# A change to a kernel

A Trainium2 kernel in raw Bass. Each change is traced through the code before it is run; then its result is given, and at the end why.

## The inputs

From the reference program:

~~~python
D_MODEL = 1024
BATCH = 1
SEQ = 1024
DEPTH = 1
DEC_BATCH = 8
DEC_SEQ = 8
PAST_LEN = 2048
PAGE_SIZE = 128
HEAD_DIM = 64
N_RWKV_HEADS = 8
RWKV_WIDTH = N_RWKV_HEADS * HEAD_DIM
N_Q_HEADS = 8
N_KV_HEADS = 2
GROUP = N_Q_HEADS // N_KV_HEADS
ATT_WIDTH = N_Q_HEADS * HEAD_DIM
KV_WIDTH = N_KV_HEADS * HEAD_DIM
MIX_WIDTH = RWKV_WIDTH + ATT_WIDTH
DECAY_LORA = 64
AAA_LORA = 64
GATE_LORA = 128
RWKV_COLS = 3 * RWKV_WIDTH + DECAY_LORA + AAA_LORA + GATE_LORA
IN_COLS = RWKV_COLS + ATT_WIDTH + 2 * KV_WIDTH
RWKV_SPLITS = (RWKV_WIDTH, 2 * RWKV_WIDTH, 3 * RWKV_WIDTH,
               3 * RWKV_WIDTH + DECAY_LORA, 3 * RWKV_WIDTH + DECAY_LORA + AAA_LORA)
WINDOW = 128
ROPE_THETA = 500000.0
ROPE_DIM = HEAD_DIM // 4
D_FF = 2816
N_ADA = 9
NORM_EPS = 1e-5
LNX_EPS = 64e-5
NEG_INF = -1e30
kernel_name = 'hymba_rwkv7_swa_sink_macaron_adaln_step'
~~~

The reference program's inputs, by name, type and shape:

~~~text
x_prompt: float32 [1, 1024, 1024]
x_sample: float32 [8, 8, 1024]
c_prompt: float32 [1, 1024]
c_sample: float32 [8, 1024]
state_wkv: float32 [1, 8, 8, 64, 64]
state_shift: float32 [1, 8, 1792]
cache_k: float32 [1, 8, 128, 2, 64]
cache_v: float32 [1, 8, 128, 2, 64]
w_ada: float32 [1, 1024, 9216]
b_ada: float32 [1, 9216]
norm_ffn1: float32 [1, 1024]
ffn1_w_gu: float32 [1, 1024, 5632]
ffn1_w_down: float32 [1, 2816, 1024]
norm_mix: float32 [1, 1024]
w_in: float32 [1, 1024, 2560]
mu_shift: float32 [1, 1792]
rwkv_w0: float32 [1, 512]
rwkv_w2: float32 [1, 64, 512]
rwkv_a0: float32 [1, 512]
rwkv_a2: float32 [1, 64, 512]
rwkv_g2: float32 [1, 128, 512]
rwkv_k_k: float32 [1, 512]
rwkv_k_a: float32 [1, 512]
rwkv_r_k: float32 [1, 8, 64]
ln_x_w: float32 [1, 512]
ln_x_b: float32 [1, 512]
attn_sinks: float32 [1, 8]
w_out: float32 [1, 1024, 1024]
norm_ffn2: float32 [1, 1024]
ffn2_w_gu: float32 [1, 1024, 5632]
ffn2_w_down: float32 [1, 2816, 1024]
norm_final: float32 [1024]
~~~

## The kernel

This version passes the check below. Parts that the changes do not touch are left out, as marked.

~~~python
from contextlib import ExitStack
import numpy as np
import concourse.bass as bass
from concourse import mybir
F32 = mybir.dt.float32
F32R = mybir.dt.float32r
ALU = mybir.AluOpType
ACT = mybir.ActivationFunctionType
AX = mybir.AxisListType
P = 128
D = 1024
KD = D // P
NP_TOK = 1024
NSEQ = 8
TSEQ = 8
NS_TOK = NSEQ * TSEQ
T = NP_TOK + NS_TOK
D_FF = 2816
# ... lines 19 to 29 left out
NT = len(TILES)
# ... lines 31 to 36 left out
    at, out = 0, {}
# ... lines 38 to 44 left out
KB = 1024
TB = T * 4
CONST_AT = BASE
X_AT = BASE + 17 * KB
HH_AT = X_AT + KD * TB
HL_AT = HH_AT + KD * TB
WT_AT = HL_AT + KD * TB
ACT_AT = WT_AT + 64 * KB
TMP_AT = ACT_AT + 4 * TB
END = 229368
SLOT = 1472
# ... lines 56 to 60 left out
def make_constants():
# ... lines 62 to 73 left out
    before, upto = lo[:, None] < lc[None, :], lo[:, None] <= lc[None, :]
# ... lines 75 to 90 left out
    row = 2 * np.arange(PAIRS)[:, None] + (p // HD)[None, :]
# ... lines 92 to 119 left out
class Core:
    def __init__(self, nc, dram, ctx):
        self.nc, self.dram, self.ctx = nc, dram, ctx
        self.phase_sems = []
        self.psum = [ctx.enter_context(nc.psum_tensor(f"bank{i}", [P, 512], F32)) for i in range(8)]
# ... lines 125 to 152 left out
        self.mx, self.neg_mx, self.sums, self.es = ([small[:, 16 * j + 4 * i:16 * j + 4 * i + 4] for j in range(2)] for i in range(4))
# ... lines 154 to 156 left out
    def at(self, name, off, shape, dt=F32):
        assert off % 4 == 0 and off + 4 * int(np.prod(shape[1:])) <= END, name
        return self.nc.alloc_sbuf_tensor_at(name, shape, dt, offset=off)
    def c(self, name):
        a, n = CONST_COL[name]
        return self.const[:, a:a + n]
    def sem(self, name):
        sem = self.nc.alloc_semaphore(name)
        self.phase_sems.append(sem)
        return sem
# ... lines 167 to 180 left out
class Ada:
    def __init__(self, k, name, buffers, bank):
        self.k, self.bank = k, k.psum[bank]
        self.buffers = [k.at(f"{name}{j}", at, [P, 2, D]) for j, at in enumerate(buffers)]
        self.loaded = [k.sem(f"{name}_loaded{j}") for j in range(len(buffers))]
        self.used, self.rows, self.turned, self.added = (k.sem(f"{name}_{n}") for n in ("used", "rows", "turned", "added"))
        self.sems = (*self.loaded, self.used, self.rows, self.turned, self.added)
        self.view = k.dram["w_ada"][0].rearrange("(q k p) (i n) -> q p i k n", p=P, k=2, n=D)
# ... lines 189 to 199 left out
    def turn(self, pe, n, out):
        pe.wait_ge(self.rows, n + 1)
        for h in range(2):
            ins = pe.transpose(out[:, P * h:P * h + P], self.k.mod_rows[:, P * h:P * h + P], self.k.c("ident"))
        ins.then_inc(self.turned, 1)
# ... lines 205 to 207 left out
    def add(self, dve, n, i, out):
        k = self.k
        at = slice(KD * i, KD * i + KD) if isinstance(i, int) else bass.ds(KD * i, KD)
# ... lines 211 to 224 left out
class Norm:
    def __init__(self, k, name, i_shift, bank, sq_at, t_at, root_at):
        self.k, self.i_shift = k, i_shift
        self.bank = k.psum[bank:bank + NT]
        self.sq = [k.at(f"{name}_sq{j}", sq_at + 4 * SLOT * j, [P, KD // 2, TW]) for j in range(2)]
        self.t = [k.at(f"{name}_t{j}", t_at + SLOT * j, [P, TW]) for j in range(4)]
        self.ts = k.at(f"{name}_ts", t_at + 4 * SLOT, [P, KD, NS_TOK])
        self.root = [k.at(f"{name}_root{t}", root_at + 384 * t, [P, TW // 4]) for t in range(NT)]
        (self.sq_done, self.sq_used, self.root_done, self.inv_done, self.spread_mm, self.t_done, self.hi_done,
         self.lo_even, self.lo_odd, self.samples_done) = (
            k.sem(f"{name}_{n}") for n in ("sq_done", "sq_used", "root_done", "inv_done", "spread_mm", "t_done",
                                           "hi_done", "lo_even", "lo_odd", "samples_done"))
# ... lines 237 to 239 left out
    def squares(self, act, t, j, after=None):
# ... lines 241 to 245 left out
        act.activation(self.sq[j][:, :, 0:n], self.k.x[:, 4 * j:4 * j + 4, a:a + n], ACT.Square).then_inc(self.sq_done, 1)
    def means(self, pe, t):
        w = TILES[t][1] // 4
        for c in range(KD):
            if c % 4 == 0:
                pe.wait_ge(self.sq_done, 2 * t + c // 4 + 1)
# ... lines 252 to 256 left out
    def roots(self, act, t):
        w = TILES[t][1] // 4
        act.wait_ge(self.sq_used, 2 * t + 2)
        act.activation(self.root[t][:, 0:w], self.bank[t][:, 384:384 + w], ACT.Sqrt, bias=self.k.c("eps")).then_inc(self.root_done, 1)
    def inverse(self, dve, t):
        w = TILES[t][1] // 4
        dve.wait_ge(self.root_done, t + 1)
        dve.reciprocal(self.root[t][:, 0:w], self.root[t][:, 0:w]).then_inc(self.inv_done, 1)
    def spread(self, pe, t):
        w = TILES[t][1] // 4
        pe.wait_ge(self.inv_done, t + 1)
# ... lines 268 to 271 left out
    def step(self, dve, t, c):
# ... lines 273 to 275 left out
        if v >= 4:
            if c % 2:
                dve.wait_ge(self.lo_odd, (v - 3) // 2)
            else:
                dve.drain()
# ... lines 281 to 286 left out
    def scaled(self, dve, t, inverse_next):
        for c in range(KD):
            self.step(dve, t, c)
            if c == 4 and inverse_next:
                self.inverse(dve, t + 1)
        if t == NT - 1:
            self.samples(dve)
    def low(self, dve, t, c, done):
        a, n = self.spans(t)
        dve.wait_ge(self.hi_done, KD * t + c + 1)
        dve.scalar_tensor_tensor(self.k.hl[:, c, a:a + n], self.t[c % 4][:, 0:n], self.k.mod(self.i_shift, c),
                                 self.k.hh[:, c, a:a + n].bitcast(F32), ALU.add, ALU.subtract).then_inc(done, 1)
# ... lines 299 to 315 left out
    def samples(self, dve):
# ... lines 317 to 322 left out
        dve.drain()
        dve.tensor_tensor(ts4, ts4, over(self.i_shift + 1), ALU.mult)
        dve.drain()
        dve.tensor_tensor(ts4, ts4, over(self.i_shift), ALU.add)
        dve.drain()
        dve.tensor_copy(k.hh[:, :, NP_TOK:T], self.ts[:])
        dve.drain()
        dve.tensor_tensor(k.hl[:, :, NP_TOK:T], self.ts[:], k.hh[:, :, NP_TOK:T].bitcast(F32), ALU.subtract
                          ).then_inc(self.samples_done, 1)
    def ready(self, eng, t):
        eng.wait_ge(self.hi_done, KD * (t + 1))
        eng.wait_ge(self.lo_even, KD // 2 * (t + 1))
        eng.wait_ge(self.lo_odd, KD // 2 * (t + 1))
        if t == NT - 1:
            eng.wait_ge(self.samples_done, 1)
    def act(self, act):
        for t in range(NT):
            for j in range(2):
                self.squares(act, t, j)
            if t == 0:
                self.roots(act, 0)
            else:
                self.highs(act, t - 1, True)
        self.highs(act, NT - 1, False)
# ... lines 347 to 355 left out
def three_passes(pe, out, pairs):
    last = len(pairs) - 1
    for n, (wh, wl, rh, rl) in enumerate(pairs):
        pe.matmul(out, wh, rh, start=(n == 0), stop=False)
        pe.matmul(out, wh, rl, start=False, stop=False)
        ins = pe.matmul(out, wl, rh, start=False, stop=(n == last))
    return ins
def add_gated(dve, k, i_gate, c, tile, bank, scratch):
# ... lines 364 to 370 left out
    ins = dve.scalar_tensor_tensor(x[:, a:a + np_], bank[:, 0:np_], gate[:, 0:1], x[:, a:a + np_], ALU.mult, ALU.add)
    if np_ < n:
        ins = dve.tensor_tensor(per_seq(scratch), per_seq(bank[:, np_:n]), over_tokens(gate[:, 1:9]), ALU.mult)
        dve.drain()
        dve.tensor_tensor(x[:, NP_TOK:T], x[:, NP_TOK:T], scratch, ALU.add)
    return ins
class Inputs:
    NX = NP_TOK // P + 1
    def __init__(self, k, norm, ada):
        self.k, self.norm, self.ada, self.turned = k, norm, ada, k.psum[7][:, 256:512]
        self.x_in = [k.at(f"x_in{j}", WT_AT + 24 * KB + 4096 * j, [P, D]) for j in range(self.NX)]
        self.rows1 = k.at("rows1", WT_AT + 60 * KB, [P, P])
        self.rows2 = k.at("rows2", WT_AT + 60 * KB + 512, [P, P])
        self.c_rows = k.at("c_rows", HH_AT + 64 * KB, [9, D])
        self.first_in, self.const_in, self.rows_in, self.c_in = (k.sem(n) for n in ("first_in", "const_in", "rows_in", "c_in"))
        self.silu_done, self.par_mm, self.par_done, self.c_mm, self.c_done = (
            k.sem(n) for n in ("silu_done", "par_mm", "par_done", "c_mm", "c_done"))
        self.x_loaded = [k.sem(f"x_loaded{j}") for j in range(self.NX)]
        self.x_turned, self.x_low, self.x_high = (k.sem(n) for n in ("x_turned", "x_low", "x_high"))
    def tokens(self, j):
        return min(P, T - P * j)
    def sync_first(self, sp):
# ... lines 393 to 398 left out
        sp.dma_start(self.x_in[-1][0:NS_TOK, :], d["x_sample"].rearrange("s t n -> (s t) n")).then_inc(self.x_loaded[-1], 16)
# ... lines 400 to 411 left out
    def pool(self, pool):
        d = self.k.dram
        for names, tile, at in ((ROWS1, self.rows1, AT1), (ROWS2, self.rows2, AT2)):
            for name, n in names:
                src = d[name]
                flat = src.rearrange("(n p) -> n p", p=P) if len(src.shape) == 1 else (
                    src[0].rearrange("(n p) -> n p", p=P) if len(src.shape) == 2 else
                    src[0].rearrange("(n h) i -> n (h i)", h=2))
                pool.dma_start(tile[at[name]:at[name] + n, :], flat).then_inc(self.rows_in, 16)
    def pe(self, pe):
        k, norm, ada, ident = self.k, self.norm, self.ada, self.k.c("ident")
        def turn(j):
            n = self.tokens(j)
            pe.wait_ge(self.x_loaded[j], 16)
            if j >= 2:
                pe.wait_ge(self.x_low, j - 1)
                pe.wait_ge(self.x_high, j - 1)
            for c in range(KD):
                ins = pe.transpose(k.psum[2 * (j % 2) + c // 4][:, (c % 4) * n:(c % 4) * n + n],
                                   self.x_in[j][0:n, P * c:P * c + P], ident[0:n, 0:n])
            ins.then_inc(self.x_turned, 1)
# ... lines 433 to 444 left out
        pe.transpose(k.psum[6][:, N1:N1 + N2], self.rows2[0:N2, :], ident[0:N2, 0:N2]).then_inc(self.par_mm, 1)
# ... lines 446 to 461 left out
    def act(self, act):
# ... lines 463 to 468 left out
        def squares(t):
# ... lines 470 to 487 left out
    def dve(self, dve):
# ... lines 489 to 504 left out
        norm.inverse(dve, 0)
        for j in range(6, self.NX):
            evac(j)
        norm.inverse(dve, 1)
        norm.inverse(dve, 2)
    def dve_mods(self, dve):
        for n in range(2):
# ... lines 512 to 517 stand in the diff
    i_gate = i_shift + 2
    FC = 2
    NGRP = D_FF // P // FC
    NU = FC * NT
    ND = KD * NT
    up_raw = k.at(f"{name}_up_raw", WT_AT, [P, KD, 2, P])
    up_hi = [k.at(f"{name}_up_hi{j}", WT_AT + (8 + 16 * j) * KB, [P, KD, 2, P], F32R) for j in range(FC)]
    up_lo = [k.at(f"{name}_up_lo{j}", WT_AT + (16 + 16 * j) * KB, [P, KD, 2, P], F32R) for j in range(FC)]
    dn_raw = k.at(f"{name}_dn_raw", WT_AT + 40 * KB, [P, FC, D])
# ... lines 527 to 532 left out
    scratch = k.at(f"{name}_scratch", TMP_AT + 4 * SLOT, [P, 2, NS_TOK])
    norm = Norm(k, name, i_shift, 4, ACT_AT, WT_AT + 56 * KB, TMP_AT + 4 * SLOT + 512)
    up_in, up_hi_done, up_lo_done = (k.sem(f"{name}_{n}") for n in ("up_in", "up_hi_done", "up_lo_done"))
    dn_in, dn_hi_done, dn_lo_done = (k.sem(f"{name}_{n}") for n in ("dn_in", "dn_hi_done", "dn_lo_done"))
    gate_mm, up_mm, gate_free, up_free = (k.sem(f"{name}_{n}") for n in ("gate_mm", "up_mm", "gate_free", "up_free"))
    act_done, dn_mm, dn_free = (k.sem(f"{name}_{n}") for n in ("act_done", "dn_mm", "dn_free"))
    gu = w_gu[0].rearrange("(k p) (h f n) -> p f k h n", p=P, h=2, n=P)
    dn = w_down[0].rearrange("(g c p) n -> p g c n", p=P, c=FC)
    if first:
        ada = Ada(k, "ada", [HH_AT + 8 * KB * s for s in range(8)] + [WT_AT + KB * a for a in (24, 32, 40, 48)], 7)
        late = Ada(k, "late", [WT_AT + 40 * KB], 7)
        late_turned = k.psum[0][:, 0:256]
        inputs = Inputs(k, norm, ada)
        win = k.win = InWeights(k)
        mix = k.mix = Norm(k, "mix", 3, 0, WT_AT + 8 * KB, WT_AT + 20 * KB, WT_AT + 28 * KB)
        x_final, k.spilled = k.sem("x_final"), k.sem("x_spilled")
# ... lines 549 to 554 stand in the diff
        def _(sp):
            def load_up(f):
                for h in range(2):
                    sp.dma_start(up_raw[:, :, h, :], gu[:, f, :, h].rearrange("p o k n -> p (o k) n") if not isinstance(f, int)
                                 else gu[:, f, :, h]).then_inc(up_in, 16)
            def load_dn(g):
                sp.dma_start(dn_raw[:], dn[:, 0] if g is None else dn[:, bass.ds(g, 1)].rearrange("p o c n -> p (o c) n")
                             ).then_inc(dn_in, 16)
            if first:
# ... lines 564 to 570 left out
            sp.wait_ge(up_lo_done, 1)
# ... lines 572 to 574 left out
            def next_up(g, j):
                sp.wait_ge(up_lo_done, FC * g + j + 2)
# ... lines 577 to 596 left out
            with sp.Fori(LATE.stop, NGRP - 1) as g:
# ... lines 598 to 600 left out
            if first:
                sp.wait_ge(up_lo_done, FC * NGRP)
                win.load(sp, 0, win.first[0])
                win.load(sp, 1, win.first[1])
# ... lines 605 to 610 stand in the diff
                pool.wait_ge(up_hi_done, count)
                pool.tensor_tensor(up_lo[j][:], up_raw[:], up_hi[j][:].bitcast(F32), ALU.subtract
                                   ).then_inc(up_lo_done, 1)
            def dn_tail(count):
                pool.wait_ge(dn_hi_done, count)
                pool.tensor_tensor(dn_lo[:], dn_raw[:], dn_hi[:].bitcast(F32), ALU.subtract).then_inc(dn_lo_done, 1)
            if first:
# ... lines 618 to 625 left out
            with pool.Fori(0, NGRP - 1) as g:
                up_tail(0, FC * g + 3)
                up_tail(1, FC * g + 4)
                dn_tail(g + 2)
# ... lines 630 to 635 stand in the diff
                (a, n), u = TILES[t], NT * j + t
                for h, (free, done) in enumerate(((gate_free, gate_mm), (up_free, up_mm))):
                    pe.wait_ge(free, NU * g + u + 1)
# ... lines 639 to 651 stand in the diff
            def downs(g):
                pe.wait_ge(dn_lo_done, g + 1)
                for t in range(NT):
                    for c in range(KD):
                        down(g, t, c)
            def group(g, modulation=False):
                for j in range(FC):
                    pe.wait_ge(up_lo_done, FC * g + j + 1)
                    for t in range(NT):
                        u = NT * j + t
                        up(g, j, t)
                        if modulation and 1 <= u <= 4:
                            if u == 1:
                                pe.wait_ge(dn_free, ND * g + 4)
# ... lines 666 to 671 left out
            def first_group():
                for j in range(FC):
                    pe.wait_ge(up_lo_done, j + 1)
                    for t in range(NT):
# ... lines 676 to 680 left out
                        if j == 0:
# ... lines 682 to 686 left out
                            if t == 2:
                                gate.turn(pe, gate_n, gate_turned)
                pe.wait_ge(gate.added, gate_n + 1)
                downs(0)
            def last_group():
                g = NGRP - 1
                for j in range(FC):
                    pe.wait_ge(up_lo_done, FC * g + j + 1)
# ... lines 695 to 700 stand in the diff
                        if t >= 1 and c == 3:
                            mix.means(pe, t - 1)
                        if t == 1 and c == KD - 1:
                            mix.spread(pe, 0)
            if first:
                pe.sem_inc(late.used, 4)
                inputs.pe(pe)
            else:
                norm.pe(pe)
            first_group()
# ... lines 711 to 720 stand in the diff
                n = TILES[u % NT][1]
                act.wait_ge(gate_mm, NU * g + u + 1)
                act.wait_ge(up_free, NU * g + u + 1)
                act.activation(silu[u % 2][:, 0:n], k.psum[2 * (u % 2)][:, 0:n], ACT.Silu).then_inc(gate_free, 1)
            act.sem_inc(gate_free, 2)
            if first:
# ... lines 727 to 731 left out
            for u in range(NU):
                swish(0, u)
            with act.Fori(1, NGRP) as g:
                for u in range(NU):
                    swish(g, u)
            if first:
                for j in range(2):
                    mix.squares(act, 0, j, x_final)
                mix.roots(act, 0)
# ... lines 741 to 746 stand in the diff
                dve.wait_ge(up_in, 32 * count)
                if used is not None:
                    dve.wait_ge(up_mm, used)
                dve.tensor_copy(up_hi[j][:], up_raw[:]).then_inc(up_hi_done, 1)
# ... lines 751 to 755 left out
            def gated(g, u):
                j, (a, n) = u // NT, TILES[u % NT]
                dve.wait_ge(gate_free, NU * g + u + 3)
                dve.wait_ge(up_mm, NU * g + u + 1)
                dve.tensor_tensor(prod[u % 2][:, 0:n], silu[u % 2][:, 0:n], k.psum[2 * (u % 2) + 1][:, 0:n],
                                  ALU.mult).then_inc(up_free, 1)
                dve.drain()
                dve.tensor_copy(a_hi[:, j, a:a + n], prod[u % 2][:, 0:n])
# ... lines 764 to 773 stand in the diff
                    if u % NT == NT - 1:
                        j = u // NT
                        up_head(j, FC * g + FC + j + 1, NU * g + NT * (j + 1))
                    if modulation and u == 4:
                        late.copy(dve, g)
                if modulation:
                    late.add(dve, g - 1, g + 2, late_turned)
                for v in range(ND):
                    summed(g, v)
                dn_head(g + 2, ND * g + ND)
            def first_group():
                for u in range(NU):
# ... lines 786 to 793 left out
                    if u % NT == NT - 1:
                        up_head(u // NT, FC + u // NT + 1, u + 1)
                for v in range(ND):
                    summed(0, v)
                dn_head(2, ND)
            def last_group():
                g = NGRP - 1
                for u in range(NU):
# ... lines 802 to 808 stand in the diff
                finish_mods(dve, k, 4)
                for v in range(ND):
                    t, c = v // KD, v % KD
                    summed(g, v)
                    if c in (3, KD - 1):
                        dve.drain().then_inc(x_final, 1)
                    if t == 1 and c == 6:
                        mix.inverse(dve, 0)
# ... lines 817 to 819 left out
            dve.sem_inc(dn_free, 4)
            dve.sem_inc(up_free, 2)
# ... lines 822 to 838 left out
class InWeights:
    def __init__(self, k):
        w = k.dram["w_in"][0]
        self.wu = w[:, 0:U_COLS].rearrange("(k p) (f n) -> p f k n", p=P, n=P)
        self.wq = w[:, U_COLS:U_COLS + RW].rearrange("(k p) (h c n) -> p c k h n", p=P, h=2, n=HD)
        self.wkv = w[:, U_COLS + RW:].rearrange("(k p) (f n) -> p f k n", p=P, n=P)
        self.first = [k.at(f"w_in_first{j}", WT_AT + 4 * KB * j, [P, KD, P]) for j in range(2)]
        self.raw = [k.at(f"w_in_raw{j}", R2_AT + 4 * KB * j, [P, KD, P]) for j in range(2)]
        hi = [k.at(f"w_in_hi{j}", at, [P, KD, P], F32R) for j, at in enumerate((GATE_AT, GATE_AT + 8 * KB, WT_AT + 40 * KB))]
        lo = [k.at(f"w_in_lo{j}", at, [P, KD, P], F32R) for j, at in enumerate((GATE_AT + 4 * KB, GATE_AT + 12 * KB, WT_AT + 44 * KB))]
        self.hi, self.lo = hi, lo
        self.loaded = [k.sem(f"w_in_loaded{j}") for j in range(2)]
        self.hi_done, self.lo_done = k.sem("w_in_hi_done"), k.sem("w_in_lo_done")
# ... lines 852 to 856 left out
        f, sem = WIN_ORDER[n], self.loaded[n % 2]
# ... lines 858 to 879 left out
NA = len(ATT_UNITS)
NK = WINDOW + TSEQ
def input_projection(k):
# ... lines 883 to 897 left out
    sq_done, ss_mm, ss_done, root_done = (k.sem(f"kk_{n}") for n in ("sq_done", "ss_mm", "ss_done", "root_done"))
    k.shift_out, k.cache_out = k.sem("shift_out"), k.sem("cache_out")
# ... lines 900 to 904 left out
    zeroed, tab_in, roped, sink_in, v_mm, v_done, rows_done, v_out = (
        k.sem(f"att_{n}") for n in ("zeroed", "tab_in", "roped", "sink_in", "v_mm", "v_done", "rows_done", "v_out"))
# ... lines 907 to 912 left out
    LAST = 2 * NA + 2
    NC = len(WIN_ORDER)
    NR = NSEQ * UC
    TAIL = NP_TOK - TILES[2][0]
    def at(n, t):
        return 2 * t + n + 1 if n < 2 else NT * n + t + 1
    def bank(n, t):
        return k.psum[3 + t] if n == 1 else k.psum[t]
# ... lines 921 to 932 left out
    def rows(s):
# ... lines 934 to 937 left out
    with k.nc.Block() as block:
        @block.sync
        def _(sp):
# ... lines 941 to 964 left out
            for n in range(4, NC):
# ... lines 966 to 969 left out
                if n == 8:
                    for src, dst in (("cache_k", "sample_k"), ("cache_v", "sample_v")):
                        sp.dma_start(d[dst][0, :, 0:WINDOW - TSEQ].rearrange("s w h n -> s (w h n)"),
                                     d[src][0, :, TSEQ:WINDOW].rearrange("s w h n -> s (w h n)")).then_inc(k.cache_out, 16)
                    sp.wait_ge(rows_done, 1)
                    sp.dma_start(d["prompt_k"][0, 0].rearrange("w h n -> w (h n)"), k.k_rows[:]).then_inc(k.cache_out, 16)
# ... lines 976 to 996 left out
        def _(pool):
            for n in range(1, NC):
# ... lines 999 to 1006 left out
                if n == N_QKV + 2:
                    pool.wait_ge(roped, 5)
                    pool.tensor_copy(q_new[:].rearrange("p s (c t) -> p s c t", t=TSEQ),
                                     k.qkv[:, 0:4, NP_TOK:T].rearrange("p c (s t) -> p s c t", t=TSEQ)).then_inc(q_done, 1)
        @block.tensor
        def _(pe):
# ... lines 1013 to 1021 left out
            def key_sums(m):
                pe.wait_ge(sq_done, m + 1)
# ... lines 1024 to 1086 left out
            def weighted(u):
# ... lines 1088 to 1266 left out
        def _(dve):
# ... lines 1268 to 1271 left out
            def add_previous(n, t):
# ... lines 1273 to 1275 left out
                upto = min(width, TAIL) if t == 2 else width
# ... lines 1277 to 1355 left out
UNITS = [(t, m) for t in range(len(UTILES)) for m in range(PAIRS)]
NU = len(UNITS)
def sums_to_rows(k, pe, bank, m, sq):
    for t, (a, n) in enumerate(UTILES):
        ins = pe.matmul(bank[32 * t:32 * t + 8, 0:n], k.c("to_rows")[:, 8 * m:8 * m + 8], sq[:, a:a + n],
                        start=(m == 0), stop=(m == PAIRS - 1))
# ... lines 1362 to 1367 left out
        ins = row_to_heads(k, pe, banks[t], m, t, rows)
    return ins
def rwkv_keys(k):
# ... lines 1371 to 1378 left out
    turned = k.psum[5][:, 0:256]
    lora_mm, rates_done, back_mm, kk_done, kf_done = (
        k.sem(f"pr_{n}") for n in ("lora_mm", "rates_done", "back_mm", "kk_done", "kf_done"))
    sum_done, exp_done, b_done, bonus_in, bonus_mm, bonus_done, scaled = (
        k.sem(f"pr_{n}") for n in ("sum_done", "exp_done", "b_done", "bonus_in", "bonus_mm", "bonus_done", "scaled"))
# ... lines 1384 to 1404 left out
    with k.nc.Block() as block:
        @block.sync
        def _(sp):
            for s in range(1, 8):
                if s >= 3:
                    sp.wait_ge(ada.used, s - 2)
                ada.load(sp, 6 + s // 4, s % 4, s % 3)
            sp.wait_ge(k.shift_out, 32)
# ... lines 1413 to 1453 left out
        def _(act):
# ... lines 1455 to 1462 left out
            def key_factors(t):
                act.wait_ge(rates_done, 2 * PAIRS * (t + 1))
                for m in range(PAIRS):
                    act.activation(cut(k.bon, m, t), cut(k.bb, m, t), ACT.Identity, scale=k.p2("rwkv_k_a", m),
                                   bias=k.one_ka[:, m:m + 1]).then_inc(kf_done, 1)
# ... lines 1468 to 1510 left out
        def _(dve):
# ... lines 1512 to 1522 left out
            def scale(i):
# ... lines 1524 to 1582 left out
class ChunkSet:
    def __init__(self, k, n, at):
        self.mb = k.at(f"mb{n}", at, [P, 2, PAIRS, HD])
        self.mk = k.at(f"mk{n}", at + 2 * KB, [P, 2, PAIRS, HD])
        self.vk_tok = k.at(f"vk_tok{n}", at + 4 * KB, [P, 2, PAIRS, HD])
        self.b_tok = k.at(f"b_tok{n}", at + 6 * KB, [P, PAIRS, HD])
        self.tt = k.at(f"tt{n}", at + 7 * KB, [P, PAIRS, HD])
        self.v_tok, self.k_tok = self.vk_tok[:, 0], self.vk_tok[:, 1]
class Local:
    def __init__(self, k, s, at):
        self.s = s
        self.t = k.at(f"t{s}", at, [P, PAIRS, HD])
        self.x = k.at(f"x{s}", at + KB, [P, PAIRS, HD])
        self.bank = [k.psum[2 * s + n] for n in range(2)]
        self.pe, self.dve, self.tok, self.tt_done = (
            k.sem(f"local{s}_{n}") for n in ("pe_steps", "dve_steps", "tok_done", "tt_done"))
# ... lines 1599 to 1632 left out
def rwkv_heads(k):
# ... lines 1634 to 1647 left out
    rows = k.at("gn_rows", X_AT + 4 * TB, [P, 384])
# ... lines 1649 to 1692 left out
        m, a, n, _ = unit(i)
# ... lines 1694 to 1704 left out
    with k.nc.Block() as block:
# ... lines 1706 to 1722 left out
                pool.tensor_tensor(cs.tt[:], cs.tt[:], folded("ident"), ALU.add).then_inc(st.tt_done, 1)
# ... lines 1724 to 1770 left out
        def _(pe):
            ident = k.c("ident")
# ... lines 1773 to 1916 left out
            def sums(i):
# ... lines 1918 to 2067 left out
        def _(dve):
# ... lines 2069 to 2085 left out
                dve.tensor_tensor(st.t[:], st.t[:], folded("ident"), ALU.add).then_inc(st.dve, 1)
# ... lines 2087 to 2113 left out
            def inverse(group):
                r, n = ((slice(0, 40), 384), (slice(64, 72), 256))[group]
                dve.wait_ge(f_root, group + 1)
                dve.reciprocal(rows[r, 0:n], rows[r, 0:n]).then_inc(f_inv, 1)
            def scaled(i):
                dve.wait_ge(f_back, i + 1)
                m, a, n, _ = unit(i)
                o = tokens(k.u, i)
                dve.scalar_tensor_tensor(o, o, k.p2("ln_x_w", m), work_bank(i)[:, 0:n], ALU.mult, ALU.mult).then_inc(f_scaled, 1)
# ... lines 2123 to 2132 left out
            def sample_norm(step):
# ... lines 2134 to 2141 left out
                elif step == "inverse":
                    dve.wait_ge(n_root, 1)
                    dve.reciprocal(rows[SROWS, 0:HD], rows[SROWS, 0:HD]).then_inc(n_inv, 1)
                elif step == "scaled":
                    dve.wait_ge(n_back, 1)
                    dve.tensor_tensor(o, o, half(bank_smp, 1), ALU.mult)
                    dve.drain()
# ... lines 2149 to 2211 left out
        def _(act):
# ... lines 2213 to 2224 left out
            def square(i):
                act.wait_ge(f_dev, i + 1)
                if i >= 4:
                    act.wait_ge(f_sum, i - 3)
                act.activation(sq_of(i), tokens(k.u, i), ACT.Square).then_inc(f_sq, 1)
            def root(group):
                r, n = ((slice(0, 40), 384), (slice(64, 72), 256))[group]
                act.wait_ge(f_var, group + 1)
                act.activation(rows[r, 0:n], rows[r, 0:n], ACT.Sqrt).then_inc(f_root, 1)
# ... lines 2234 to 2244 left out
            for i in range(NI):
# ... lines 2246 to 2258 left out
                if NI - PAIRS <= i:
                    m = i - (NI - PAIRS)
                    act.wait_ge(bonus_full, m + 1)
                    act.activation(k.bon[:, m], k.bon[:, m], ACT.Identity, bias=k.p2("ln_x_b", m), scale=1.0).then_inc(bias_done, 1)
# ... lines 2263 to 2296 left out
            act.copy(wo.hi[0][:], wo.first[:]).then_inc(wo.hi_done, 1)
            for i in range(FSAMPLE):
                if i % 2 == 1 and i < 2 * PAIRS:
                    state_out(i // 2)
                if i == 6:
                    act.wait_ge(n_var, 1)
                    act.activation(rows[SROWS, 0:HD], rows[SROWS, 0:HD], ACT.Sqrt).then_inc(n_root, 1)
                if i >= 2:
                    high(i - 2)
                if i == 3:
                    act.wait_ge(n_dev, 1)
                    act.activation(sq_s[:], sample(k.u), ACT.Square).then_inc(n_sq, 1)
# ... lines 2309 to 2334 left out
class OutWeights:
    def __init__(self, k, slots):
        self.w = k.dram["w_out"][0]
        self.first = k.at("w_out_first", X_AT + 18 * TB, [P, KD, P])
        self.raw = [k.at(f"w_out_raw{j}", at, [P, KD, P]) for j, at in enumerate((R2_AT + 4 * KB, R2_AT + 24 * KB))]
        halves = [k.at(f"w_out_split{j}", slots[10 - 6 * j], [P, 2, KD, P], F32R) for j in range(2)]
        self.hi, self.lo = [t[:, 0] for t in halves], [t[:, 1] for t in halves]
        self.raw_in = [k.sem(f"w_out_raw_in{j}") for j in range(2)]
        self.hi_done, self.lo_done = k.sem("w_out_hi_done"), k.sem("w_out_lo_done")
# ... lines 2344 to 2346 left out
        at = bass.ds(f, 1)
# ... lines 2348 to 2351 left out
def output_projection(k):
    wo = k.w_out
    raw, hi, lo = wo.raw, wo.hi, wo.lo
    scratch = k.at("w_out_scratch", R2_AT, [P, 2, NS_TOK])
    mm_done, bank_free = k.sem("w_out_mm_done"), k.sem("w_out_bank_free")
    MORE = KD // 2 - 1
    with k.nc.Block() as block:
        @block.sync
        def _(sp):
            with sp.Fori(0, MORE) as i:
                for j in range(2):
                    sp.wait_ge(wo.lo_done, 2 * i + j + 1)
                    wo.load(sp, 2 * i + 2 + j, j, raw[j])
            sp.wait_ge(k.wkv_out, 16 * (2 * PAIRS + 1))
        @block.gpsimd
        def _(pool):
            def low(n, j):
                pool.wait_ge(wo.hi_done, n + 1)
                pool.tensor_tensor(lo[j], raw[j][:], hi[j].bitcast(F32), ALU.subtract).then_inc(wo.lo_done, 1)
            low(1, 1)
            with pool.Fori(0, MORE) as i:
                for j in range(2):
                    low(2 * i + 2 + j, j)
# ... lines 2375 to 2390 left out
        def _(act):
            act.dma_start(k.x[:, 4:8], k.dram["x_spill"][:, 4:8]).then_inc(k.x_back, 16)
            act.wait_ge(wo.raw_in[1], 48)
            act.copy(hi[1], raw[1][:]).then_inc(wo.hi_done, 1)
            with act.Fori(0, MORE) as i:
                for j in range(2):
                    act.wait_ge(wo.raw_in[j], 48 * (i + 2))
                    act.wait_ge(mm_done, 6 * i + 3 * j + 3)
                    act.copy(hi[j], raw[j][:]).then_inc(wo.hi_done, 1)
        @block.vector
        def _(dve):
            dve.wait_ge(k.x_back, 32)
            with dve.Fori(0, KD // 2) as i:
                for j in range(2):
# ... lines 2405 to 2492 stand in the diff
        ("sample_k", [1, NSEQ, WINDOW, 2, HD]), ("sample_v", [1, NSEQ, WINDOW, 2, HD])]
def build(nc, dram):
    with ExitStack() as ctx:
        k = Core(nc, dram, ctx)
        ffn(k, "f1", dram["ffn1_w_gu"], dram["ffn1_w_down"], 0)
        input_projection(k)
        k.release(keep=(k.cache_out, k.shift_out, k.lora_in, k.keep_in, *k.gates.sems))
        rwkv_keys(k)
        rwkv_heads(k)
# ... lines 2502 to 2508 stand in the diff
    cos, sin = rope_tables()
    given = dict(inputs, consts=np.concatenate(list(CONST.values()), axis=1), scan_keep=scan_keep(), cos=cos, sin=sin)
    nc = bacc.Bacc("TRN2", target_bir_lowering=False, num_devices=1)
    arrays, dram = {}, {}
    for name, value in given.items():
        a = np.ascontiguousarray(value)
        arrays[f"in_{name}"] = a
        dram[name] = nc.dram_tensor(f"in_{name}", a.shape, mybir.dt.from_np(a.dtype), kind="ExternalInput").ap()
    for name, shape in OUTS:
        dram[name] = nc.dram_tensor(f"out_{name}", shape, F32, kind="ExternalOutput").ap()
    dram["x_spill"] = nc.dram_tensor("x_spill", [P, KD, T], F32, kind="Internal").ap()
# ... lines 2520 to 2522 left out
~~~

## The check

Each version is built for the chip and then run in the instruction-level simulator with its race detector on. The run must end, and the outputs must be finite and agree with the reference within bounds. A version can fail by a data race, a semaphore race, a deadlock, NaN or inf, wrong values, a read of memory that it has not written, or a refusal by the build. The simulator fills memory that was never written with NaN and refuses most reads of bytes that still belong to an earlier tile.

## Change 1, to the kernel above

~~~diff
--- before.py
+++ after.py
@@ -512,6 +512,99 @@
             self.ada.copy(dve, n)
             self.ada.add(dve, n, n, self.turned)
         finish_mods(dve, self.k, 1)
+class Outputs:
+    TOKENS = [(0, 128), (128, 128), (256, 108), (364, 128), (492, 128), (620, 108), (728, 128), (856, 128), (984, 104)]
+    SETS = [0, 1, 0, 1, 0, 2, 1, 0, 2]
+    LAST = 6
+    def __init__(self, k):
+        self.k = k
+        self.weight = k.at("y_weight", WT_AT, [P, D])
+        self.rows = [k.at(f"y_rows{j}", WT_AT + 8 * KB + 4096 * j, [P, D]) for j in range(len(self.TOKENS))]
+        self.squares = k.at("y_squares", WT_AT + 44 * KB, [P, 2, D // 2])
+        self.sums = k.at("y_sums", TMP_AT + 4 * SLOT + 512, [P, len(self.TOKENS), 4])
+        self.weight_in, self.x_final, self.turned, self.root_done, self.inv_done, self.half_done, self.rows_done, self.y_out = (
+            k.sem(f"y_{n}") for n in ("weight_in", "x_final", "turned", "root_done", "inv_done", "half_done", "rows_done", "y_out"))
+    def bank(self, j, h):
+        return self.k.psum[(0, 2, 6)[self.SETS[j]] + h][0:self.TOKENS[j][1], :]
+    def col(self, j, i):
+        return self.sums[0:self.TOKENS[j][1], j, i:i + 1]
+    def row(self, j, h):
+        return self.rows[j][0:self.TOKENS[j][1], D // 2 * h:D // 2 * h + D // 2]
+    def turn(self, pe, j, chunks):
+        a, n = self.TOKENS[j]
+        for c in chunks:
+            ins = pe.transpose(self.bank(j, c // 4)[:, P * (c % 4):P * (c % 4) + P], self.k.x[:, c, a:a + n], self.k.c("ident"))
+        return ins
+    def pe_tile(self, pe, j):
+        pe.wait_ge(self.x_final, j // 3 + 1)
+        if 2 <= j <= 4:
+            pe.wait_ge(self.rows_done, j - 1)
+        self.turn(pe, j, range(KD)).then_inc(self.turned, 1)
+    def pe_first_half(self, pe, j):
+        pe.wait_ge(self.x_final, 2 + 4)
+        pe.wait_ge(self.rows_done, j - 2)
+        self.turn(pe, j, range(4)).then_inc(self.turned, 1)
+    def pe_end(self, pe):
+        pe.wait_ge(self.x_final, 2 + KD - 1)
+        for j in range(self.LAST, len(self.TOKENS)):
+            self.turn(pe, j, range(4, KD - 1))
+        pe.wait_ge(self.x_final, 2 + KD)
+        for j in range(self.LAST, len(self.TOKENS)):
+            self.turn(pe, j, range(KD - 1, KD)).then_inc(self.turned, 1)
+    def square(self, act, j, h):
+        act.activation(self.squares[0:self.TOKENS[j][1], h], self.bank(j, h), ACT.Square, accum_out=self.col(j, h))
+    def root(self, act, j):
+        act.drain()
+        act.activation(self.col(j, 2), self.col(j, 1), ACT.Identity, scale=1.0 / D, bias=self.k.c("eps")[0:self.TOKENS[j][1]])
+        act.drain()
+        act.activation(self.col(j, 3), self.col(j, 0), ACT.Sqrt, scale=1.0 / D, bias=self.col(j, 2)).then_inc(self.root_done, 1)
+    def act(self, act):
+        for j in range(self.LAST):
+            act.wait_ge(self.turned, j + 1)
+            self.square(act, j, 0)
+            self.square(act, j, 1)
+            self.root(act, j)
+        for j in range(self.LAST, len(self.TOKENS)):
+            act.wait_ge(self.turned, j + 1)
+            act.drain()
+            self.square(act, j, 0)
+        for j in range(self.LAST, len(self.TOKENS)):
+            act.wait_ge(self.turned, j + 4)
+            self.square(act, j, 1)
+            self.root(act, j)
+    def inverse(self, dve, j):
+        dve.wait_ge(self.root_done, j + 1)
+        dve.reciprocal(self.col(j, 3), self.col(j, 3)).then_inc(self.inv_done, 1)
+        dve.drain()
+    def scaled(self, dve, j):
+        self.inverse(dve, j)
+        if j == 0:
+            dve.wait_ge(self.weight_in, 16)
+        for h in ((0, 1) if j < self.LAST else (1,)):
+            ins = dve.scalar_tensor_tensor(self.row(j, h), self.bank(j, h), self.col(j, 3),
+                                           self.weight[0:self.TOKENS[j][1], D // 2 * h:D // 2 * h + D // 2], ALU.mult, ALU.mult)
+        ins.then_inc(self.rows_done, 1)
+    def weighted(self, dve, j):
+        dve.wait_ge(self.turned, j + 1)
+        dve.tensor_tensor(self.row(j, 0), self.bank(j, 0), self.weight[0:self.TOKENS[j][1], 0:D // 2], ALU.mult
+                          ).then_inc(self.half_done, 1)
+    def pool(self, pool):
+        for n, j in enumerate(range(self.LAST, len(self.TOKENS))):
+            pool.wait_ge(self.half_done, n + 1)
+            pool.wait_ge(self.inv_done, j + 1)
+            pool.tensor_scalar(self.row(j, 0), self.row(j, 0), self.col(j, 3), None, ALU.mult).then_inc(self.half_done, 4)
+    def sync(self, sp):
+        k = self.k
+        for j, (a, n) in enumerate(self.TOKENS):
+            sp.wait_ge(self.rows_done, j + 1)
+            if j >= self.LAST:
+                sp.wait_ge(self.half_done, 3 + 4 * (j - self.LAST + 1))
+            upto = min(n, NP_TOK - a)
+            sp.dma_start(k.dram["y_prompt"][0, a:a + upto], self.rows[j][0:upto, :]).then_inc(self.y_out, 16)
+            if upto < n:
+                sp.dma_start(k.dram["y_sample"].rearrange("s t n -> (s t) n"), self.rows[j][upto:n, :]).then_inc(self.y_out, 16)
+        sp.wait_ge(self.y_out, 16 * (len(self.TOKENS) + 1))
+        sp.wait_ge(k.cache_out, 16 * 3)
 def ffn(k, name, w_gu, w_down, i_shift):
     nc = k.nc
     first = i_shift == 0
@@ -549,6 +642,7 @@
         gate, gate_turned, gate_n = ada, inputs.turned, 2
     else:
         gate, gate_turned, gate_n = Ada(k, "gate2", [WT_AT + KB * a for a in (24, 32, 40, 48)], 7), k.psum[7][:, 256:512], 0
+        outputs = Outputs(k)
     LATE = range(1, 4) if first else range(1, 1)
     with nc.Block() as block:
         @block.sync
@@ -605,6 +699,11 @@
                 for t, (a, n) in enumerate(TILES):
                     sp.wait_ge(x_final, 2 * t + 2)
                     sp.dma_start(k.dram["x_spill"][:, :, a:a + n], k.x[:, :, a:a + n]).then_inc(k.spilled, 16)
+            else:
+                sp.wait_ge(up_lo_done, FC * NGRP)
+                sp.dma_start(outputs.weight[:], k.dram["norm_final"].rearrange("(o n) -> o n", o=1).broadcast_to([P, D])
+                             ).then_inc(outputs.weight_in, 16)
+                outputs.sync(sp)
         @block.gpsimd
         def _(pool):
             def up_tail(j, count):
@@ -630,6 +729,8 @@
             if first:
                 win.low(pool, 0)
                 mix.odd_lows(pool, 0)
+            else:
+                outputs.pool(pool)
         @block.tensor
         def _(pe):
             def up(g, j, t):
@@ -639,13 +740,13 @@
                     three_passes(pe, k.psum[2 * (u % 2) + h][:, 0:n],
                                  [(up_hi[j][:, c, h, :], up_lo[j][:, c, h, :], k.hh[:, c, a:a + n],
                                    k.hl[:, c, a:a + n]) for c in range(KD)]).then_inc(done, 1)
-            def down(g, t, c):
+            def down(g, t, c, banks=4):
                 a, n = TILES[t]
                 if c == 0:
                     pe.wait_ge(act_done, NU * g + NT * (FC - 1) + t + 1)
                 v = KD * t + c
-                pe.wait_ge(dn_free, ND * g + v + 1)
-                three_passes(pe, k.psum[4 + v % 4][:, 0:n],
+                pe.wait_ge(dn_free, ND * g + v + 5 - banks)
+                three_passes(pe, k.psum[4 + v % banks][:, 0:n],
                              [(dn_hi[:, f, P * c:P * c + P], dn_lo[:, f, P * c:P * c + P],
                                a_hi[:, f, a:a + n], a_lo[:, f, a:a + n]) for f in range(FC)]
                              ).then_inc(dn_mm, 1)
@@ -695,6 +796,23 @@
                     for t in range(NT):
                         up(g, j, t)
                 pe.wait_ge(dn_lo_done, g + 1)
+                if not first:
+                    for c in range(KD):
+                        down(g, 0, c)
+                    pe.wait_ge(gate_free, NU * NGRP + 2)
+                    pe.wait_ge(up_free, NU * NGRP + 2)
+                    for c in range(KD):
+                        down(g, 1, c)
+                        if c in (1, 3, 5):
+                            outputs.pe_tile(pe, c // 2)
+                    for c in range(KD):
+                        down(g, 2, c, 2)
+                        if c in (0, 1, 2):
+                            outputs.pe_tile(pe, 3 + c)
+                        if c in (5, 6, 7):
+                            outputs.pe_first_half(pe, c + 1)
+                    outputs.pe_end(pe)
+                    return
                 for t in range(NT):
                     for c in range(KD):
                         down(g, t, c)
@@ -711,10 +829,9 @@
             if first:
                 with pe.Fori(LATE.start, LATE.stop) as g:
                     group(g, True)
-            with pe.Fori(LATE.stop, NGRP - (1 if first else 0)) as g:
+            with pe.Fori(LATE.stop, NGRP - 1) as g:
                 group(g)
-            if first:
-                last_group()
+            last_group()
         @block.scalar
         def _(act):
             def swish(g, u):
@@ -741,6 +858,8 @@
                 for j in range(2):
                     mix.squares(act, 1, j, x_final)
                 mix.highs(act, 0, True)
+            else:
+                outputs.act(act)
         @block.vector
         def _(dve):
             def up_head(j, count, used):
@@ -764,10 +883,10 @@
                 dve.drain()
                 dve.tensor_tensor(a_lo[:, j, a:a + n], prod[u % 2][:, 0:n], a_hi[:, j, a:a + n].bitcast(F32),
                                   ALU.subtract).then_inc(act_done, 1)
-            def summed(g, v):
+            def summed(g, v, banks=4):
                 t, c = v // KD, v % KD
                 dve.wait_ge(dn_mm, ND * g + v + 1)
-                add_gated(dve, k, i_gate, c, t, k.psum[4 + v % 4], scratch[:, v % 2]).then_inc(dn_free, 1)
+                add_gated(dve, k, i_gate, c, t, k.psum[4 + v % banks], scratch[:, v % 2]).then_inc(dn_free, 1)
             def group(g, modulation=False):
                 for u in range(NU):
                     gated(g, u)
@@ -802,7 +921,19 @@
                     gated(g, u)
                 if not first:
                     for v in range(ND):
-                        summed(g, v)
+                        t, c = v // KD, v % KD
+                        summed(g, v, 2 if t == 2 else 4)
+                        if c == KD - 1 or t == 2:
+                            dve.drain().then_inc(outputs.x_final, 1)
+                        if t == 1 and c in (4, 6):
+                            outputs.scaled(dve, c // 2 - 2)
+                        if t == 2 and c in (0, 2, 3, 5):
+                            outputs.scaled(dve, (2, None, 3, 4, None, 5)[c])
+                        if t == 2 and c >= 6:
+                            outputs.weighted(dve, c)
+                    outputs.weighted(dve, 8)
+                    for j in range(outputs.LAST, len(outputs.TOKENS)):
+                        outputs.scaled(dve, j)
                     return
                 dve.wait_ge(dn_lo_done, NGRP)
                 win.high(dve, 0)
@@ -2405,88 +2536,6 @@
                     for t in range(NT):
                         dve.wait_ge(mm_done, 6 * i + 3 * j + t + 1)
                         add_gated(dve, k, 5, 2 * i + j, t, k.psum[3 * j + t], scratch[:, j]).then_inc(bank_free, 1)
-def store_output(k):
-    x_now = [k.at(f"x_now{j}", WT_AT + 4096 * j, [P, KD, P]) for j in range(2)]
-    rows = [k.at(f"y_rows{j}", WT_AT + 4096 * (2 + j), [P, D]) for j in range(2)]
-    squares = k.at("y_squares", WT_AT + 4096 * 4, [P, D])
-    weight = k.at("y_weight", WT_AT + 4096 * 5, [P, D])
-    sums = [k.at(f"y_sums{j}", WT_AT + 4096 * 6 + 32 * j, [P, 4]) for j in range(2)]
-    weight_in, now_done, turned, sq_done, sum_done, root_done, rows_done = (
-        k.sem(f"y_{n}") for n in ("weight_in", "now_done", "turned", "sq_done", "sum_done", "root_done", "rows_done"))
-    y_out = [k.sem(f"y_out{j}") for j in range(2)]
-    NTT = NP_TOK // P
-    yv = k.dram["y_prompt"][0].rearrange("(i j p) n -> j p i n", p=P, j=2)
-    def tiles(eng, body):
-        with eng.Fori(0, NTT // 2 - 1) as i:
-            for j in range(2):
-                body(i, j, P, P)
-        body(NTT // 2 - 1, 0, P, P)
-        body(NTT // 2 - 1, 1, P, NS_TOK)
-        body(NTT // 2, 0, NS_TOK, 0)
-    with k.nc.Block() as block:
-        @block.vector
-        def _(dve):
-            def take(i, j, n):
-                dve.wait_ge(turned, 2 * i + j + 1)
-                dve.tensor_scalar(x_now[j][:, :, 0:n], k.x[:, :, bass.ds(256 * i + 128 * j, n)], 1.0, None, ALU.mult
-                                  ).then_inc(now_done, 1)
-            def tile(i, j, n, n_next):
-                if n_next:
-                    take(i + j, 1 - j, n_next)
-                dve.wait_ge(sq_done, 2 * i + j + 1)
-                dve.tensor_tensor(sums[j][0:n, 2:3], sums[j][0:n, 0:1], sums[j][0:n, 1:2], ALU.add).then_inc(sum_done, 1)
-                dve.wait_ge(root_done, 2 * i + j + 1)
-                dve.reciprocal(sums[j][0:n, 3:4], sums[j][0:n, 3:4])
-                dve.drain()
-                dve.wait_ge(y_out[j], 16 * i + 16)
-                for h in range(2):
-                    col = slice(512 * h, 512 * h + 512)
-                    ins = dve.scalar_tensor_tensor(rows[j][0:n, col], k.psum[2 * j + h][0:n, :], sums[j][0:n, 3:4],
-                                                   weight[0:n, col], ALU.mult, ALU.mult)
-                ins.then_inc(rows_done, 1)
-            dve.sem_inc(rows_done, 2)
-            take(0, 0, P)
-            dve.wait_ge(weight_in, 16)
-            tiles(dve, tile)
-        @block.tensor
-        def _(pe):
-            def tile(i, j, n, n_next):
-                pe.wait_ge(now_done, 2 * i + j + 1)
-                pe.wait_ge(rows_done, 2 * i + j + 1)
-                for c in range(KD):
-                    ins = pe.transpose(k.psum[2 * j + c // 4][0:n, P * (c % 4):P * (c % 4) + P], x_now[j][:, c, 0:n],
-                                       k.c("ident"))
-                ins.then_inc(turned, 1)
-            pe.sem_inc(turned, 2)
-            tiles(pe, tile)
-        @block.scalar
-        def _(act):
-            def tile(i, j, n, n_next):
-                act.wait_ge(turned, 2 * i + j + 3)
-                for h in range(2):
-                    ins = act.activation(squares[0:n, 512 * h:512 * h + 512], k.psum[2 * j + h][0:n, :], ACT.Square,
-                                         accum_out=sums[j][0:n, h:h + 1])
-                ins.then_inc(sq_done, 1)
-                act.wait_ge(sum_done, 2 * i + j + 1)
-                act.activation(sums[j][0:n, 3:4], sums[j][0:n, 2:3], ACT.Sqrt, scale=1.0 / D, bias=k.c("eps")[0:n]
-                               ).then_inc(root_done, 1)
-                act.drain()
-            tiles(act, tile)
-        @block.sync
-        def _(sp):
-            sp.dma_start(weight[:], k.dram["norm_final"].rearrange("(o n) -> o n", o=1).broadcast_to([P, D])
-                         ).then_inc(weight_in, 16)
-            for j in range(2):
-                sp.sem_inc(y_out[j], 16)
-            with sp.Fori(0, NTT // 2) as i:
-                for j in range(2):
-                    sp.wait_ge(rows_done, 2 * i + j + 3)
-                    sp.dma_start(yv[j][:, bass.ds(i, 1)].rearrange("p o n -> p (o n)"), rows[j][:]).then_inc(y_out[j], 16)
-            sp.wait_ge(rows_done, NTT + 3)
-            sp.dma_start(k.dram["y_sample"].rearrange("s t n -> (s t) n"), rows[0][0:NS_TOK, :]).then_inc(y_out[0], 16)
-            sp.wait_ge(y_out[0], 16 * (NTT // 2 + 2))
-            sp.wait_ge(y_out[1], 16 * (NTT // 2 + 1))
-            sp.wait_ge(k.cache_out, 16 * 3)
 OUTS = [("y_prompt", [1, NP_TOK, D]), ("y_sample", [NSEQ, TSEQ, D]), ("prompt_wkv", [1, 1, 8, HD, HD]),
         ("prompt_shift", [1, 1, U_COLS]), ("prompt_k", [1, 1, WINDOW, 2, HD]), ("prompt_v", [1, 1, WINDOW, 2, HD]),
         ("sample_wkv", [1, NSEQ, 8, HD, HD]), ("sample_shift", [1, NSEQ, U_COLS]),
@@ -2502,7 +2551,6 @@
         output_projection(k)
         k.release(keep=(k.cache_out,))
         ffn(k, "f2", dram["ffn2_w_gu"], dram["ffn2_w_down"], 6)
-        store_output(k)
 def kernel(**inputs):
     import concourse.bacc as bacc
     from concourse.bass_utils import run_bass_kernel_spmd
~~~

### Trace

1. Hunks in order.
- New class `Outputs`: `y_weight`, nine `y_rows`, `y_squares`, `y_sums`, eight semaphores, PSUM pairs 0-1, 2-3, 6-7, and code for PE, ACT, DVE, Pool and SP.
- `ffn`, second call: builds `outputs`.
- SP: loads the weight after `up_lo_done`, then `outputs.sync`.
- Pool: `outputs.pool` at the end.
- PE: `down` gains `banks`; `last_group` interleaves transposes; the Fori ends at `NGRP - 1` in both calls.
- ACT: `outputs.act`. DVE: `summed` gains `banks`; the last group interleaves `scaled` and `weighted`.
- `store_output` and its call are removed.

2. Space. `y_weight` takes WT_AT+0..4K, inside `up_raw` (0..8K). `y_rows` take 8K..44K, over `up_hi`/`up_lo` (8K..40K) and half of `dn_raw` (40K..48K). `y_squares` takes 44K..48K. `y_sums` takes 9·4·4 = 144 bytes where the norm's `root` tiles began. Nothing grows past an existing extent.

3. Can the weight load overwrite a live `up_raw`? SP waits `up_lo_done, FC * NGRP` = 22. Pool's last `up_lo` has then read `up_raw`, and it had waited for `up_hi_done`, so DVE's copy has read it too. Closed.

4. Can rows or squares overwrite live weights? The first ACT square waits `turned` 1. PE reaches that transpose after all its `up` matmuls and after `pe.wait_ge(dn_lo_done, g + 1)`. By the Trainium skill's TensorE page, matmuls complete in program order, so the `up_hi`/`up_lo` reads have ended. `dn_raw` was read by Pool before `dn_lo_done`, and by DVE before that. DVE writes rows only after `root_done` or `turned`. Closed. `y_sums` lies beyond `scratch` (2·64·4 = 512 bytes), and the norm roots were consumed before the last group.

5. Bank reuse in `down`. `dve.sem_inc(dn_free, 4)` seeds 4, so a wait for v+5−banks means at least v+1−banks sums are done in this group.
- With 4 banks, v=8 needs 5 sums (0..4), and bank 4 was last used by v=4. Good.
- v=16 with 2 banks needs 15 sums, and bank 4's previous user is v=12. v=17 uses bank 5, previous user v=13. v=18 needs 17 sums, so v=16 is read. v=23 needs 22, so v=21 is read.
- `summed` uses `2 if t == 2 else 4`, matching. In the sample tile `add_gated` puts the increment on the product that reads the bank, before the final add to x; that suffices for the bank.

6. Are banks 0-3 free for transposes? Before t=1, PE waits `gate_free` and `up_free` for `NU * NGRP + 2` = 68, the seed 2 plus all 66. ACT and DVE have read every gate and up bank. Banks 6-7 for tile 5: it follows `down(g, 2, 2, 2)`, whose wait proves sums 0..16 finished reading, including v=14 and 15. Closed.

7. `x_final`: v=7 gives 1, v=15 gives 2, then t=2 gives 3..10. Each follows `dve.drain()`, so the sample add has landed. Tiles 0-2 (tokens 0..363) wait 1 and 3-5 (364..727) wait 2. First halves of 6-8 wait 6, which means t=2 chunks 0..3. The end waits 9 for chunks 4..6 and 10 for chunk 7. The counts match the chunks read.

8. Output pairs follow `SETS`: 0,1,0,1,0,2,1,0,2. Tile 2 waits `rows_done` 1 (tile 0 read), tile 3 waits 2, tile 4 waits 3. Tiles 6, 7, 8 wait 4, 5, 6, for tiles 3, 4, 5 of the same pair. ACT's squares of the old tile precede `root_done`, which DVE's row product needs. Closed.

9. Does the interleave deadlock?
- t=1: PE does downs 0,1, tile 0, downs 2,3, tile 1, downs 4,5, tile 2. DVE reaches `scaled(0)` after sum 12, which needs down c=4; tile 0 is earlier on PE. Tile 2 needs rows 1, and DVE's path to it needs nothing later on PE. `scaled(1)` after sum 14 needs tile 1, already issued.
- t=2: sum 16, then `scaled(2)` (tile 2 is earlier). PE tile 3 needs rows 2, tile 4 needs rows 3. Sum 18, then `scaled(3)`; sum 19, `scaled(4)`; sum 21, `scaled(5)`. Each tile was issued before the down in question.
- First half 6 follows down 21 and needs x_final 6 and rows 4, both before sum 21. Half 7 needs rows 5; half 8 needs rows 6, from `scaled(5)` after sum 21. Down 22 needs sum 20 and down 23 needs sum 21.
- DVE then does sum 22, `weighted(6)` (`turned` 7), sum 23, `weighted(7)`, `weighted(8)` (`turned` 9). The end's `turned` 10..12 need x_final 10, issued before those. No cycle.

10. ACT: tiles 0..5 wait `turned` j+1. `root` drains between the accumulations, the Identity and the Sqrt. Halves 6-8 wait 7, 8, 9 with a drain before each reuse of squares half 0. Second halves wait 10, 11, 12. The result is sqrt(s0/D + s1/D + eps), the removed formula. Bias is a [n,1] fp32 column. Fine.

11. `half_done` has two writers: DVE adds 1 three times, Pool adds 4. Can Pool's wait n=1 (≥2) be met by its own 4? It can numerically. But Pool's first +4 also waits `inv_done` 7, whose reciprocal stands behind all three `weighted` on DVE's strict FIFO. All three increments therefore precede any +4, and wait n=0 (≥1) can be met only by `weighted`. For tile 7, `inv_done` 8 additionally follows `dve.drain()`. SP's waits are 7, 11, 15, equal to 3+4·(n+1). The sum is unambiguous because 3 is always in it first. It closes through `inv_done`, not through the count alone.

12. Unordered reads of one bank: ACT's `square(j, 0)` and DVE's `weighted(j)` for j=6..8 both wait only `turned` j+1 and read the same bank and quadrants. Nothing orders them. The Trainium skill's PSUM page says two readers at once in one bank × quadrant also raise `PSUM_COLLISION`. Do they coincide? For j=6, ACT may start at once, while DVE must first do sum 22, which needs down 22: six matmuls of 360 columns issued after the transposes. For j=7, down 23 intervenes likewise. For j=8, DVE has sum 23 with its sample ops and `weighted(7)` ahead, while ACT needs four short transposes. Overlap is unlikely but not excluded. As memory accesses, both are reads, so values are not at risk in a happens-before check.

13. Same-bank writes: `pe_end` writes only the h=1 banks of each pair, while `weighted` and `square(j, 0)` read h=0. Different banks. Chunks are disjoint column blocks, and these transposes do not accumulate.

14. Operands: Pool's `tensor_scalar` has only SBUF operands. DVE's products take one PSUM input each, and SBUF inputs start at partition 0. `weighted` follows `scaled(0)`, which waited `weight_in` 16. PE transposes give [n,128] from [128,n] with n ≤ 128.

15. Stores: `rows_done` counts tiles in order; tile 8 splits as 40 prompt rows and 64 sample rows. Ten DMAs give 160 = 16·(9+1). `cache_out` 48 is still waited, and it is kept by `release`. The removed block's semaphores and buffers have no other printed user.

16. Weighing: data, bank reuse, counts and progress all close. The riskiest new access is the row-half update by Pool, closed by `pool.wait_ge(self.inv_done, j + 1)` behind DVE's order. The remaining risk is the unordered ACT and DVE reads of step 12, then the two-writer `half_done`. The forecast is a pass.

Verdict before the run: it passes the check (chance of passing: 75 in 100).

### Result

The version failed with a data race.

~~~text
PsumBankConflict: PSUM bank conflict (core 0): DVE READ(bank2) and the earlier Activation READ(bank2) both use PSUM bank 2, partitions 0-31, and nothing orders them: the earlier instruction is Activation instruction #775 and engine DVE is only synchronized with Activation instructions through #774.
Prior Instruction I-16711 : ACT Activation out=[dt.float32@y_squares_14604_set:[[1024, 128], [1, 512]], dt.float32@y_sums_14605_set+24:[[36, 128], [1, 1]]] in=[dt.float32@bank2_set:[[512, 128], [1, 512]], 0, 1, 0] func=ActivationFunctionType.Square 
Current Instruction I-17324 : DVE TensorTensor wait:S[y_turned]>=7 out=[dt.float32@y_rows6_14601_set:[[1024, 128], [1, 512]]] in=[dt.float32@bank2_set:[[512, 128], [1, 512]], dt.float32@y_weight_14594_set:[[1024, 128], [1, 512]]] op=AluOpType.mult  update:S[y_half_done]++1
~~~

## Trying a fix

Step 12 already found this. Activation #775 is `square(6, 0)` and I-17324 is `weighted(6)`, which waits only `y_turned` >= 7; both read bank 2. Tiles 7 and 8 repeat it on banks 0 and 6. DVE needs a completion signal from each first-half square.

~~~diff
--- before.py
+++ after.py
@@ -525,4 +525,5 @@
         self.weight_in, self.x_final, self.turned, self.root_done, self.inv_done, self.half_done, self.rows_done, self.y_out = (
             k.sem(f"y_{n}") for n in ("weight_in", "x_final", "turned", "root_done", "inv_done", "half_done", "rows_done", "y_out"))
+        self.half_squared = k.sem("y_half_squared")
     def bank(self, j, h):
         return self.k.psum[(0, 2, 6)[self.SETS[j]] + h][0:self.TOKENS[j][1], :]
@@ -553,5 +554,5 @@
             self.turn(pe, j, range(KD - 1, KD)).then_inc(self.turned, 1)
     def square(self, act, j, h):
-        act.activation(self.squares[0:self.TOKENS[j][1], h], self.bank(j, h), ACT.Square, accum_out=self.col(j, h))
+        return act.activation(self.squares[0:self.TOKENS[j][1], h], self.bank(j, h), ACT.Square, accum_out=self.col(j, h))
     def root(self, act, j):
         act.drain()
@@ -568,5 +569,5 @@
             act.wait_ge(self.turned, j + 1)
             act.drain()
-            self.square(act, j, 0)
+            self.square(act, j, 0).then_inc(self.half_squared, 1)
         for j in range(self.LAST, len(self.TOKENS)):
             act.wait_ge(self.turned, j + 4)
@@ -587,4 +588,5 @@
     def weighted(self, dve, j):
         dve.wait_ge(self.turned, j + 1)
+        dve.wait_ge(self.half_squared, j - self.LAST + 1)
         dve.tensor_tensor(self.row(j, 0), self.bank(j, 0), self.weight[0:self.TOKENS[j][1], 0:D // 2], ALU.mult
                           ).then_inc(self.half_done, 1)
~~~

Each `weighted(j)` now waits for the square of the same first half, counts 1, 2, 3 from one writer. ACT needs only `turned` 7 to 9 for them, and PE issues those transposes without needing any `weighted`, so no cycle arises. The later h=1 reads are ordered by `root_done`. No SBUF is added, only one semaphore. What remains is a fault hidden behind this one, such as the two writers of `half_done`, which `inv_done` appears to order. Chance of passing: 88 in 100.

The patched version passed the check.

The pass confirms that ordering the first-half reads removes the conflict, and no second fault showed. The patched version was not run on a chip. It cures the fault: `weighted(j)` starts only after the same tile's first-half square, giving up their possible overlap. `dve.wait_ge(self.turned, j + 1)` is now redundant, since the square already waited for that count. No other printed place needs the mend.

## Why change 1 failed

The Trainium skill's PSUM page decides the case: any two engines that access one bank × quadrant at the same time collide, reads against reads included, and the check refuses such a pair when nothing orders it. One PE increment that releases both readers orders neither behind the other.

Before the change, the removed `store_output` was protected: ACT's squares raised `sq_done`, and DVE's row product came after both `sq_done` and `root_done`. `weighted` dropped that dependency.

On a chip, overlapping reads raise `PSUM_COLLISION` and return wrong data; whether these two overlap in time there is not run.

The trace in hindsight. Step 12 had the real pair, the shared wait and the rule, then set them aside: "As memory accesses, both are reads, so values are not at risk in a happens-before check." That assumed the checker looks only at bytes with a writer, though the PSUM page says colliding readers mostly get wrong data. Its talk of sum 22 and down 22 estimates timing and supplies no ordering edge. Step 16 then ranked an unordered pair as residual risk and forecast a pass.

Step 8's "Closed" is sound: the earlier tiles whose banks are reused are among tiles 0 to 5, where `scaled` waits `root_done` behind ACT's squares; `weighted` was the one reader without that wait.

The second risk, `half_done` with two writers, stands unchanged in the patched version and raised no complaint there; step 11's `inv_done` argument agrees with that.

To carry over. When a change lets ACT and DVE both read a PSUM bank after one PE semaphore, find a wait, direct or through other engines, that puts one behind the other: two reads of one bank and quadrant that nothing orders are a conflict, and likely timing is not an order.
